# A change to a kernel

A Trainium2 kernel in raw Bass. Each change is traced through the code before it is run; then its result is given, and at the end why.

## The inputs

From the reference program:

~~~python
D_MODEL = 1024
BATCH = 1
SEQ = 1024
DEPTH = 1
MLA_HEADS = 8
QK_NOPE_DIM = 128
QK_ROPE_DIM = 64
V_HEAD_DIM = 128
Q_LORA_RANK = 384
KV_LORA_RANK = 256
MLA_WIDTH = MLA_HEADS * V_HEAD_DIM
QK_HEAD_DIM = QK_NOPE_DIM + QK_ROPE_DIM
ROPE_THETA = 10000.0
ATTN_BLOCK = 128
SSM_HEAD_DIM = 64
SSM_HEADS = 16
SSM_WIDTH = SSM_HEADS * SSM_HEAD_DIM
SSM_GROUPS = 2
SSM_STATE = 128
CONV_WIDTH = 4
CHUNK = 128
CONV_CH = SSM_WIDTH + 2 * SSM_GROUPS * SSM_STATE
MIX_WIDTH = MLA_WIDTH + SSM_WIDTH
IN_SPLITS = (Q_LORA_RANK, KV_LORA_RANK + QK_ROPE_DIM, MLA_WIDTH, CONV_CH, SSM_HEADS, SSM_WIDTH)
IN_WIDTH = sum(IN_SPLITS)
DEEPNORM_ALPHA = (2.0 * DEPTH) ** 0.25
DEEPNORM_BETA = (8.0 * DEPTH) ** -0.25
RMS_EPS = 1e-6
LN_EPS = 1e-5
kernel_name = "hybrid_mla_ssd_parallel_heads_deepnorm_adaln"
_drawn_inputs = setup_inputs
def setup_inputs(seed: int = 0) -> dict:
    key = jax.random.key(seed)
    ks = jax.random.split(key, 20)
    f32 = jnp.float32
    n = lambda k, shape, s: jax.random.normal(k, shape, f32) * s
    L = DEPTH
    dt0 = jnp.exp(jax.random.uniform(ks[12], (L, SSM_HEADS), f32, math.log(1e-3), math.log(1e-1)))
    return {
        "x": jax.random.normal(ks[0], (BATCH, SEQ, D_MODEL), f32),
        "c": jax.random.normal(ks[1], (BATCH, D_MODEL), f32),
        "positions": jnp.broadcast_to(jnp.arange(SEQ, dtype=jnp.int32), (BATCH, SEQ)),
        "w_ada": n(ks[2], (L, D_MODEL, 3 * D_MODEL), 0.5 * D_MODEL ** -0.5),
        "b_ada": n(ks[3], (L, 3 * D_MODEL), 0.02),
        "w_in": n(ks[4], (L, D_MODEL, IN_WIDTH), D_MODEL ** -0.5),
        "q_norm_g": 1.0 + n(ks[5], (L, Q_LORA_RANK), 0.05),
        "w_qb": n(ks[6], (L, Q_LORA_RANK, MLA_HEADS * QK_HEAD_DIM), Q_LORA_RANK ** -0.5),
        "kv_norm_g": 1.0 + n(ks[7], (L, KV_LORA_RANK), 0.05),
        "w_kvb": n(ks[8], (L, KV_LORA_RANK, MLA_HEADS * (QK_NOPE_DIM + V_HEAD_DIM)), KV_LORA_RANK ** -0.5),
        "conv_w": n(ks[9], (L, CONV_WIDTH, CONV_CH), CONV_WIDTH ** -0.5),
        "conv_b": n(ks[10], (L, CONV_CH), 0.02),
        "dt_bias": dt0 + jnp.log(-jnp.expm1(-dt0)),
        "a_log": jnp.log(jax.random.uniform(ks[13], (L, SSM_HEADS), f32, 1.0, 16.0)),
        "d_skip": 1.0 + n(ks[14], (L, SSM_HEADS), 0.1),
        "ssm_norm_g": 1.0 + n(ks[15], (L, SSM_WIDTH), 0.05),
        "w_out": n(ks[16], (L, MIX_WIDTH, D_MODEL), DEEPNORM_BETA * MIX_WIDTH ** -0.5),
        "ln_g": 1.0 + n(ks[17], (L, D_MODEL), 0.05),
        "ln_b": n(ks[18], (L, D_MODEL), 0.02),
    }
def setup_inputs(seed=0):
    import zlib
    import numpy as np
    out = dict(_drawn_inputs(seed))
    spreads = {}
    factors = {'b_ada': 5.685,
     'q_norm_g': 8.0,
     'w_qb': 4.023,
     'kv_norm_g': 8.0,
     'conv_b': 8.0,
     'd_skip': 5.303,
     'ssm_norm_g': 6.446,
     'ln_b': 2.909}
    for name, (base, spread) in spreads.items():
        noise = np.random.default_rng([zlib.crc32(name.encode()), seed]).standard_normal(out[name].shape)
        drawn = base * np.exp(spread * noise) if base else spread * noise
        out[name] = __import__('jax').numpy.asarray(drawn.astype(out[name].dtype))
    for name, factor in factors.items():
        out[name] = (out[name] * factor).astype(out[name].dtype)
    return out
~~~

## The kernel

This version passes the check below. Parts that the changes do not touch are left out, as marked.

~~~python
from contextlib import ExitStack
import numpy as np
import concourse.bass as bass
from concourse import mybir
F32 = mybir.dt.float32
F32R = mybir.dt.float32r
I32 = mybir.dt.int32
ALU = mybir.AluOpType
ACT = mybir.ActivationFunctionType
AX = mybir.AxisListType
P = 128
D = 1024
S = 1024
KT = D // P
HB = 512
NHALF = S // HB
HEADS = 8
ROPE = 64
QW = 192
QLT = 3
KLT = 2
LAT = QLT + KLT
SSM_H = 16
NST = 8
CONVT = 12
TAPS = 4
CHUNKS = S // P
W_KV_ROPE = 640
W_ZATT = 704
W_XBC = 1728
W_DT = 3264
W_ZSSM = 3280
Z_ATT0 = 5
Z_SSM0 = 13
C_CONVW, C_CONVB, C_QG, C_KVG, C_SG, NVEC = 24, 72, 84, 87, 89, 97
ALPHA = 2.0 ** 0.25
RMS_EPS = 1e-6
LN_EPS = 1e-5
SCALE = 192.0 ** -0.5
NEG = -1.0e30
MAGIC = 12582912.0
# ... lines 42 to 44 left out
RT = 4
RING = 4
TURNED = (0, 1, 2, 3, 4, 6, 8, 10)
DT0, AC0 = 64, 96
B0 = 64
R_HI, R_LO, R_SEL, NROPEC = 4, 5, 6, 14
def build_layer(nc, x, c, pos, w_ada, b_ada, w_in, qg, w_qb, kvg, w_kvb, conv_w, conv_b, dt_bias,
                a_log, d_skip, ssmg, w_out, ln_g, ln_b, const_in, out):
    scr = nc.dram_tensor("proj_scratch", [21, P, S], F32).ap()
    scy = nc.dram_tensor("ssm_scratch", [NST, P, S], F32).ap()
    scg = nc.dram_tensor("ssm_gated_scratch", [NST, P, S], F32).ap()
    sco = nc.dram_tensor("attn_scratch", [HEADS, P, S], F32).ap()
    ctx = ExitStack()
    with ctx:
        def at(offset, spec):
            made = []
            for name, shape, dt in spec:
                made.append(nc.alloc_sbuf_tensor_at(name, shape, dt, offset=offset))
                offset += -(-int(np.prod(shape[1:])) * 4 // 32) * 32
            return made, offset
        def sem(name):
            return ctx.enter_context(nc.semaphore(name))
        base = -(-nc.sbuf_base // 64) * 64
        (ident, ones, mask_qk, mask_ls, colv, modc, gate_b, dsk, dsr, dtb, alg, ccol, rcst, selc, small), end_c = at(base, [
            ("ident", [P, P], F32), ("ones", [P, P], F32), ("mask_qk", [P, P], F32), ("mask_ls", [P, P], F32),
            ("colv", [P, NVEC], F32), ("modc", [P, 16], F32), ("gate_b", [P, D], F32), ("dsk", [P, NST], F32), ("dsr", [P, SSM_H], F32),
            ("dtb", [P, 1], F32), ("alg", [P, 1], F32), ("ccol", [P, KT], F32), ("rcst", [P, NROPEC], F32), ("selc", [P, 8], F32R),
            ("small", [P, 32], F32)])
# ... lines 73 to 108 left out
        MX, OW = HB * 4, D * 4
# ... lines 110 to 115 left out
        (res, lgb, lbb, yn, bns, gm), e = at(reg_b + 28 * 1024, [
            ("res", [P, CHUNKS, D], F32), ("lgb", [P, D], F32), ("lbb", [P, D], F32), ("yn", [P, RT, D], F32),
            ("bns", [P, CHUNKS, 24], F32), ("gm", [P, RT, D], F32)])
        assert e <= ta_at
        bank = [ctx.enter_context(nc.psum_tensor(f"bank{i}", [P, 2, HB], F32)) for i in range(4)]
        def bk(i):
            return bank[i // 2][:, i % 2, :]
        FIRST = (2, 3, 0, 1, 4, 5, 6, 7, 8, 9)
        def unit_at(u, h):
            return FIRST.index(u) if isinstance(h, int) and h == 0 else u
        def unit_bank(u, h):
            if isinstance(h, int) and h == 0:
                return bk(4 + FIRST.index(u) % 4)
            return bk(6) if u in (1, 3) else bk(7)
        HW_PART = (slice(0, 768), slice(768, 1280))
# ... lines 131 to 225 left out
        sr_inverse = sem("sr_inverse")
        mx_in = [sem(f"mx_in{q}") for q in range(RING)]
        mx_norm = sem("mx_norm")
        ow_in = [sem(f"ow_in{q}") for q in range(RING)]
        gated_mixed = sem("gated_mixed")
        e_hi = sem("e_hi")
        e_split = sem("e_split")
        o_mm = sem("o_mm")
        bank_done = sem("bank_done")
        left_done = sem("left_done")
        res_ready = sem("res_ready")
        res_in = sem("res_in")
        ln_in = sem("ln_in")
        rs_ready = sem("rs_ready")
        norm_ready = sem("norm_ready")
        root_ln = sem("root_ln")
        stat_ready = sem("stat_ready")
        var_ready = sem("var_ready")
        gain_ready = sem("gain_ready")
        y_final = sem("y_final")
        y_final_pool = sem("y_final_pool")
        done = [sem(f"out_stored{q}") for q in range(RT)]
        block = ctx.enter_context(nc.Block())
        class Chain:
            def __init__(self, eng, s):
                self.eng, self.s, self.n, self.base = eng, s, 0, 0
            def link(self, ins):
                ins.then_inc(self.s, 1)
                self.n += 1
                self.eng.wait_ge(self.s, self.base + self.n)
            def loop(self, i, per):
                self.start, self.per = self.n, per
                self.base, self.n = self.start + per * i, 0
            def end(self, count):
                assert self.n == self.per, (self.n, self.per)
                self.base, self.n = 0, self.start + self.per * count
        RIGHT, LEFT = slice(HB, D), slice(0, HB)
        def dt_columns(w):
            return w[:, 0, :, ROPE:P].rearrange("p k (r h) -> p k r h", h=16)
        def u_low(eng, k):
            eng.wait_ge(uf_ready, k + 1)
            return eng.tensor_tensor(ul[:, k, :], uf[:, k % 2, :], uh[:, k, :].bitcast(F32), ALU.subtract)
        def rope_sum(eng, h):
            eng.wait_ge(qr_swapped, 32 * h + 32)
            eng.tensor_tensor(ta[:], ta[:], tb[:], ALU.add).then_inc(qr_sum, 1)
        def rope_low(eng, b, h):
            qr = hd[b][4]
            eng.wait_ge(qr_hi, h + 1)
            eng.tensor_tensor(qr[64:128, :], ta[64:128, :], qr[64:128, :].bitcast(F32),
                              ALU.subtract).then_inc(qr_ready, 1)
        w3 = w_in[0].rearrange("(k p) n -> p k n", p=P)
        @block.sync
        def _(sp):
            sp.dma_start(ccol[:], c[0].rearrange("(p t) -> p t", t=KT)).then_inc(c_in, 16)
            def vectors():
                for dst, src in (
                    (vrow[0:24], b_ada[0].rearrange("(t p) -> t p", p=P)),
                    (vrow[24:72], conv_w[0].rearrange("k (j p) -> (k j) p", p=P)),
                    (vrow[72:84], conv_b[0].rearrange("(t p) -> t p", p=P)),
                    (vrow[84:87], qg[0].rearrange("(t p) -> t p", p=P)),
                    (vrow[87:89], kvg[0].rearrange("(t p) -> t p", p=P)),
                    (vrow[89:97], ssmg[0].rearrange("(t p) -> t p", p=P)),
                ):
                    sp.dma_start(dst, src).then_inc(vec_in, 16)
            def small_inputs():
                for dst, src in (
                    (gate_b[:], b_ada[0, 2 * D:3 * D].partition_broadcast(P)),
                    (dsr[:], d_skip[0].partition_broadcast(P)),
                    (rcst[:], const_in),
                    *[(dst[o:o + 16], src[0].rearrange("(h a) -> h a", a=1))
                      for dst, src in ((dtb, dt_bias), (alg, a_log)) for o in range(DT0, P, 16)],
                ):
                    sp.dma_start(dst, src).then_inc(small_in, 16)
# ... lines 299 to 314 left out
            def address(v):
                return v if isinstance(v, int) else sp.snap(v)
            def load_tile(p, col, wait):
                src = w3[:, :, bass.ds(address(col), P)]
                if wait is not None:
                    sp.wait_ge(w_split, wait)
                sp.dma_start(wraw[:, p], src).then_inc(w_in_sem[p], 16)
            def store_z(tile, p, i):
                dst = scr[bass.ds(address(i), 1)]
                sp.wait_ge(proj_evac, tile)
                sp.dma_start(dst, ost[:, p, :]).then_inc(z_out[p], 16)
            def store_y(i):
                col = address(i * P)
                sp.wait_ge(y_evac, 4 * i + 4)
                sp.dma_start(scy[:, :, bass.ds(col, P)].rearrange("j p l -> p j l"), xd[:]).then_inc(y_out, 16)
# ... lines 330 to 370 left out
            def latent(t):
                sp.wait_ge(w_split, 33 + t if t < 2 else 34)
                if t >= 2:
                    sp.wait_ge(lat_split, t - 1)
                sp.dma_start(wraw[:, t % 2], scr[t].rearrange("p (k n) -> p k n", n=P)).then_inc(lat_in[t % 2], 16)
# ... lines 376 to 391 left out
            def swap_q(h):
                sp.wait_ge(hp_evac, 2 if isinstance(h, int) and h == 0 else 10 * h + 4)
                sp.dma_start(tb[0:64], ta[64:128]).then_inc(qr_swapped, 16)
                sp.dma_start(tb[64:128], ta[0:64]).then_inc(qr_swapped, 16)
            swap_q(0)
            def mixed_and_weights(n):
                q, half, kt = n % RING, n // 16, n % 16
                if n >= RING:
                    sp.wait_ge(e_split, 2 * (n - RING) + 2)
                sp.dma_start(owr[q][:], w_out[0, kt * P:(kt + 1) * P, :]).then_inc(ow_in[q], 16)
                if kt == HEADS - 1:
                    sp.wait_ge(o_out, 16 * HEADS)
                src = sco[kt] if kt < HEADS else scg[kt - HEADS]
                sp.dma_start(mxr[q][:], src[:, half * HB:(half + 1) * HB]).then_inc(mx_in[q], 16)
# ... lines 406 to 428 left out
            def store_rows(s):
                sp.wait_ge(y_final, s + 1)
                sp.wait_ge(y_final_pool, s + 1)
                sp.dma_start(out[0, s * P:(s + 1) * P, :], yn[:, s % RT, :]).then_inc(done[s % RT], 16)
            head_weights(1, 1)
            head_io(0, True)
            with sp.Fori(1, HEADS - 2) as h:
                head_io(h, True)
            head_io(HEADS - 2, True)
            head_io(HEADS - 1, False)
            for n in range(4, 32):
                mixed_and_weights(n)
                if n == 8:
                    sp.wait_ge(pv_ready, 2 * HEADS)
                    sp.dma_start(res[:], x[0].rearrange("(s p) d -> p s d", p=P)).then_inc(res_in, 16)
                    sp.dma_start(lgb[:], ln_g[0].partition_broadcast(P)).then_inc(ln_in, 16)
                    sp.dma_start(lbb[:], ln_b[0].partition_broadcast(P)).then_inc(ln_in, 16)
                if 26 <= n < 30:
                    store_rows(n - 26)
            for s in range(RT, CHUNKS - 1):
                store_rows(s)
            for ready, r in ((y_final_pool, RIGHT), (y_final, LEFT)):
                sp.wait_ge(ready, CHUNKS)
                sp.dma_start(out[0, S - P:S, r], yn[:, RT - 1, r]).then_inc(done[RT - 1], 16)
            for q in range(RT):
                sp.wait_ge(done[q], 48 if q == RT - 1 else 32)
        @block.gpsimd
        def _(pool):
            ch = Chain(pool, poolc)
            ch.link(pool.memset(ident[:], 0.0))
            pool.affine_select(ident[:], ident[:], pattern=[[-1, P]], compare_op=ALU.not_equal, fill=1.0,
                               base=0, channel_multiplier=1).then_inc(consts, 1)
            ch.link(pool.memset(mask_qk[:], 0.0))
            pool.affine_select(mask_qk[:], mask_qk[:], pattern=[[-1, P]], compare_op=ALU.is_ge, fill=NEG,
                               base=0, channel_multiplier=1).then_inc(consts, 1)
            ch.link(pool.memset(mask_ls[:], 0.0))
            pool.affine_select(mask_ls[:], mask_ls[:], pattern=[[1, P]], compare_op=ALU.is_ge, fill=NEG,
                               base=0, channel_multiplier=-1).then_inc(consts, 1)
            pool.memset(ones[:], 1.0).then_inc(consts, 1)
            def split_tile(p, tile):
                pool.wait_ge(w_hi, tile + 1)
                pool.tensor_tensor(wl[:, p], wraw[:, p], wh[:, p].bitcast(F32), ALU.subtract).then_inc(w_split, 1)
            pool.wait_ge(w_hi, 1)
            pool.tensor_tensor(wl[:, 0, :, 0:ROPE], wraw[:, 0, :, 0:ROPE], wh[:, 0, :, 0:ROPE].bitcast(F32), ALU.subtract)
            pool.tensor_tensor(dt_columns(wl), wraw[:, 0, :, ROPE:ROPE + 16].unsqueeze(2).to_broadcast([P, KT, 4, 16]),
                               dt_columns(wh).bitcast(F32), ALU.subtract).then_inc(w_split, 1)
            split_tile(1, 1)
            for k in range(KT - 2):
# ... lines 477 to 493 left out
            def weights_low(h, part):
                r = HW_PART[part]
                pool.wait_ge(hw_hi, 2 * h + part + 1)
                pool.tensor_tensor(hwl[:, r], hwr[:, r], hwh[:, r].bitcast(F32), ALU.subtract).then_inc(hw_split, 1)
            for t in range(LAT):
                if t == 2:
# ... lines 500 to 503 left out
                pool.tensor_tensor(lo, wraw[:, t % 2].rearrange("p k n -> p (k n)"), hi.bitcast(F32),
                                   ALU.subtract).then_inc(lat_split, 1)
            def ssm_tile(h, g):
                pool.wait_ge(y_in, 16 * h + 16)
                pool.wait_ge(zy_in, 16 * h + 16)
                pool.tensor_tensor(rl[:, 1, :], rl[:, 1, :], rl[:, 0, :], ALU.mult).then_inc(yg_ready, 1)
                pool.wait_ge(yg_ready, h + 1)
                ch.link(pool.tensor_tensor(rl[:, 0, :], rl[:, 1, :], rl[:, 1, :], ALU.mult))
                pool.tensor_tensor(sqa[:, g, :], sqa[:, g, :], rl[:, 0, :], ALU.add).then_inc(sqa_ready, 1)
            def rope_query(b, h):
                rope_sum(pool, h)
                rope_low(pool, b, h)
                pool.wait_ge(qr_ready, h + 1)
            def gain_right(s):
                pool.wait_ge(norm_ready, s + 1)
                v = yn[:, s % RT, RIGHT]
                ch.link(pool.tensor_tensor(v, v, lgb[:, RIGHT], ALU.mult))
                pool.tensor_tensor(v, v, lbb[:, RIGHT], ALU.add).then_inc(y_final_pool, 1)
            def beside_head(h, b):
                weights_low(h + 1, 1)
                ssm_tile(h, 0 if not isinstance(h, int) else h // 4)
                rope_query(1 - b, h + 1)
                if not (isinstance(h, int) and h == HEADS - 2):
                    weights_low(h + 2, 0)
            weights_low(1, 0)
            pool.wait_ge(y_evac, 4 * CHUNKS)
            ch.link(pool.memset(sqa[:], 0.0))
            ch.loop(0, 2)
            with pool.Fori(0, 2) as pair:
                ch.base, ch.n = ch.start + 2 * pair, 0
                for b in range(2):
                    beside_head(2 * pair + b, b)
            ch.end(2)
            for h in range(4, 7):
                beside_head(h, h % 2)
            ssm_tile(7, 1)
            pool.wait_ge(ln_in, 32)
            for s in range(CHUNKS - 1):
                gain_right(s)
            pool.wait_ge(gain_ready, 1)
            v = yn[:, RT - 1, RIGHT]
            pool.tensor_tensor(v, v, lbb[:, RIGHT], ALU.add).then_inc(y_final_pool, 1)
        @block.tensor
        def _(pe):
            def three(dst, ah, al, bh, bl, start, stop):
                pe.matmul(dst, ah, bh, start=start, stop=False)
                pe.matmul(dst, ah, bl, start=False, stop=False)
                return pe.matmul(dst, al, bh, start=False, stop=stop)
            pe.wait_ge(consts, 4)
            def modulation(k):
                pe.wait_ge(ada_acc, k + 1)
                for part in range(2):
                    mm = pe.matmul(bk(6)[:, 2 * k + part:2 * k + part + 1], acc[:, k % 2, part * P:(part + 1) * P],
                                   ones[:, 0:1], start=True, stop=True)
                mm.then_inc(mod_mm, 1)
            def x_transposes(k):
                pe.wait_ge(x_in[k], 16)
                if k >= 1:
                    pe.wait_ge(uf_ready, k)
                for s in range(CHUNKS):
                    m = pe.transpose(bk(4 + s // 4)[:, (s % 4) * P:(s % 4 + 1) * P],
                                     xin[:, s, k * P:(k + 1) * P], ident[:])
                m.then_inc(xt_ready, 1)
            def proj_mm(p, n, k, start, stop):
                r = slice(n * HB, (n + 1) * HB)
                return three(bk(2 * p + n), wh[:, p, k, :], wl[:, p, k, :],
                             uh[:, k, r], ul[:, k, r], start, stop)
# ... lines 571 to 589 left out
            def proj_tile(p, tile):
                pe.wait_ge(w_split, tile + 1)
                for n in range(NHALF):
                    pe.wait_ge(proj_evac, 2 * tile + n - 3)
                    for k in range(KT):
                        mm = proj_mm(p, n, k, k == 0, k == KT - 1)
                    mm.then_inc(proj_ready, 1)
# ... lines 597 to 628 left out
            def acum_rows(r, c):
                if r == 0:
                    pe.wait_ge(bd_ready, c + 1)
                    pe.wait_ge(xdt_ready, c + 1)
                if r >= 2:
                    pe.wait_ge(arg_ready, 4 * c + r - 1)
                for i in range(2):
                    j = 2 * r + i
                    mm = pe.matmul(bk(4 + r % 2)[:, 2 * i * P:2 * (i + 1) * P], selc[:, j:j + 1].to_broadcast([P, P]),
                                   bd[:].rearrange("p q l -> p (q l)"), start=True, stop=True)
                mm.then_inc(acb_ready, 1)
# ... lines 640 to 657 left out
                def fill(count):
                    for _ in range(count):
                        p, n, part = next(parts)
                        proj_part(p, n, part, 2 * c + 18 + p)
# ... lines 662 to 697 left out
            def head_proj(u, b, h):
# ... lines 699 to 707 left out
                elif u >= 4:
                    pe.wait_ge(hp_evac, max(u - 3, 8 if u >= 8 else 0))
                bk7 = unit_bank(u, h)
                n = u % 2
# ... lines 712 to 747 left out
            def turn_probs(i, h):
                pe.wait_ge(p_ready, 8 * h + i + 1)
                for t0 in range(0, i + 1, 4):
                    n = TURNED[i] + t0 // 4
                    if not (isinstance(h, int) and h == 0 and n < 2):
                        pe.wait_ge(pt_split, 12 * h + n - 1)
                    for t in range(t0, min(i + 1, t0 + 4)):
                        mm = pe.transpose(bk(4 + n % 2)[:, (t - t0) * P:(t - t0 + 1) * P],
                                          prob[:, i % 2, t * P:(t + 1) * P], ident[:])
                    mm.then_inc(pt_ready, 1)
# ... lines 758 to 770 left out
            def gated_sum(u):
                if u == 0:
                    pe.wait_ge(sqa_ready, HEADS)
                    pe.wait_ge(hp_evac, 10 * HEADS)
                else:
                    pe.wait_ge(sr_copied, u)
                pe.matmul(bk(7), ones[:], sqa[:, u // 2, (u % 2) * HB:(u % 2 + 1) * HB], start=True,
                          stop=True).then_inc(sr_mm, 1)
# ... lines 779 to 854 left out
        def _(act):
# ... lines 856 to 877 left out
            def high(p, arrived, tile):
                act.wait_ge(w_in_sem[p], arrived)
                if not isinstance(tile, int) or tile >= 2:
                    act.wait_ge(proj_ready, 2 * tile - 2)
                act.activation(wh[:, p], wraw[:, p], ACT.Copy).then_inc(w_hi, 1)
            def evac(tile, p, dst):
                for n in range(NHALF):
                    act.wait_ge(proj_ready, 2 * tile + n + 1)
                    act.activation(dst[:, n * HB:(n + 1) * HB], bk(2 * p + n), ACT.Copy).then_inc(proj_evac, 1)
# ... lines 887 to 889 left out
            for n in range(NHALF):
                r = slice(n * HB, (n + 1) * HB)
                act.wait_ge(proj_ready, 4 * 0 + 1 + n)
                act.activation(dtv[DT0:P, r], bk(n)[DT0:P], ACT.Identity,
                               bias=dtb[DT0:P]).then_inc(dt_v, 1)
                act.activation(ost[0:ROPE, 0, r], bk(n)[0:ROPE], ACT.Copy).then_inc(proj_evac, 1)
            evac(1, 1, qk[:, 0, :])
            act.activation(small[DT0:P, 0:1], alg[DT0:P], ACT.Exp)
            act.wait_ge(dt_abs, 1)
            ch.link(act.activation(dtw[DT0:P], dtw[DT0:P], ACT.Exp))
            act.activation(dtw[DT0:P], dtw[DT0:P], ACT.Ln, bias=1.0).then_inc(dt_log, 1)
            for t in range(2, 6):
                evac(t, t % 2, qk[:, t - 1, :])
# ... lines 903 to 913 left out
            def conv_tile(j, p, free, before):
                if free:
                    act.wait_ge(conv_done, j - 1)
                evac(j + 6, p, xr[:, p, 3:3 + S])
                high(p, 16 * (j // 2 + 5) + (16 if p == 0 else 0), j + 8)
                if before is not None:
                    act.wait_ge(conv_done, j)
                    act.activation(cx[:, before, :], cx[:, before, :], ACT.Silu).then_inc(silu_done, 1)
# ... lines 922 to 924 left out
            for g in range(2):
                act.activation(rb[:, g, :], bank[2 + g][:].rearrange("p a b -> p (a b)"), ACT.Sqrt,
                               bias=rcst[:, 3:4], scale=1.0 / (384, 256)[g]).then_inc(root_ready, 1)
            with act.Fori(1, 6) as j2:
                for p in range(2):
# ... lines 930 to 938 left out
            def z_half(i, p, n):
                act.wait_ge(proj_ready, 4 * i + 36 + 2 * p + n + 1)
                if n == 0:
                    act.wait_ge(z_out[p], 16 * i + 16)
                act.activation(ost[:, p, n * HB:(n + 1) * HB], bk(2 * p + n), ACT.Silu).then_inc(proj_evac, 1)
            def exp_rows(r, c):
                act.wait_ge(acb_ready, 4 * c + r + 1)
                act.activation(exa[:, r % 2, :], bk(4 + r % 2), ACT.Exp).then_inc(exa_ready, 1)
            def exp_decay(r, c):
                act.wait_ge(arg_ready, 4 * c + r + 1)
                act.activation(dec[:, r % 2, :], dec[:, r % 2, :], ACT.Exp).then_inc(dec_ready, 1)
# ... lines 950 to 983 left out
            def weights_high(h, part):
                r = HW_PART[part]
                if part == 0:
                    act.wait_ge(hw_in, 64 * h + 64)
                if not isinstance(h, int) or h > 0:
                    act.wait_ge(hp_ready, 10 * h - (6, 2)[part])
                act.activation(hwh[:, r], hwr[:, r], ACT.Copy).then_inc(hw_hi, 1)
            def latent_high(t):
                hi = qlh[:, t, :] if t < QLT else ckh[:, t - QLT, :]
                act.wait_ge(lat_in[t % 2], 16 * (t // 2 + 1))
                act.activation(hi, wraw[:, t % 2].rearrange("p k n -> p (k n)"), ACT.Copy).then_inc(lat_hi, 1)
# ... lines 995 to 1014 left out
            def qr_high(b, h):
                act.wait_ge(qr_sum, h + 1)
                act.activation(hd[b][4][:], ta[:], ACT.Copy).then_inc(qr_hi, 1)
            def probs(i, b, h):
                act.wait_ge(s_max, 8 * h + i + 1)
                if not (isinstance(h, int) and h == 0 and i < 2):
                    act.wait_ge(pt_ready, 12 * h + (-2, 0, 1, 2, 3, 4, 6, 8)[i])
                n = (i + 1) * P
                act.activation(prob[:, i % 2, 0:n], bank[i % 2][:].rearrange("p a b -> p (a b)")[:, 0:n], ACT.Exp,
                               bias=small[:, 8 + i % 2:9 + i % 2], scale=SCALE,
                               accum_out=small[:, 12 + i % 2:13 + i % 2]).then_inc(exp_done, 1)
            def turned_high(i, h):
                for t0 in range(0, i + 1, 4):
                    n = TURNED[i] + t0 // 4
                    w = min(i + 1, t0 + 4) - t0
                    act.wait_ge(pt_ready, 12 * h + n + 1)
                    if n == 4:
                        act.wait_ge(pv_ready, 2 * h + 1)
                    if n == 0 and not (isinstance(h, int) and h == 0):
                        act.wait_ge(pv_ready, 2 * h)
                    act.activation(pth[:, t0:t0 + w, (i % 4) * P:(i % 4 + 1) * P],
                                   bk(4 + n % 2)[:, 0:w * P].rearrange("p (t q) -> p t q", q=P),
                                   ACT.Copy).then_inc(pt_hi, 1)
            def gated_copy(u):
                act.wait_ge(sr_mm, u + 1)
                act.activation(rs[:, u // 2, (u % 2) * HB:(u % 2 + 1) * HB], bk(7), ACT.Identity, bias=rcst[:, 3:4],
                               scale=1.0 / HB).then_inc(sr_copied, 1)
            def out_high(n):
                q = n % RING
                if n == 0:
                    act.wait_ge(hp_ready, 10 * HEADS)
                if n == 3:
                    act.wait_ge(pv_ready, 2 * HEADS - 2)
                if n >= RING:
                    m = n - RING
                    if m % 16 == 15:
                        act.wait_ge(bank_done, RT)
                    else:
                        act.wait_ge(o_mm, m - m // 16 + 1)
                act.wait_ge(ow_in[q], 16 * (n // RING + 1))
                act.activation(owh[q][:], owr[q][:], ACT.Copy).then_inc(e_hi, 1)
                act.wait_ge(mx_in[q], 16 * (n // RING + 1))
                if n % 16 >= HEADS:
                    act.wait_ge(mx_norm, 8 * (n // 16) + n % 16 - 7)
                act.activation(mxh[q][:], mxr[q][:], ACT.Copy).then_inc(e_hi, 1)
# ... lines 1060 to 1085 left out
                if u not in (2, 3):
                    hi_part(u, 0, 0)
            weights_high(1, 1)
            head(0, 0, True)
            with act.Fori(0, 2) as hp:
                head(2 * hp + 1, 1, True)
                head(2 * hp + 2, 0, True)
            head(5, 1, True)
            head(6, 0, True, False)
            head(7, 1, False)
            for u in range(4):
                gated_copy(u)
            def gated_root():
                act.wait_ge(sr_inverse, 4)
                act.activation(rs[:].rearrange("p g s -> p (g s)"), rs[:].rearrange("p g s -> p (g s)"), ACT.Sqrt
                               ).then_inc(rs_ready, 1)
            def deviation(s):
                act.wait_ge(stat_ready, s + 1)
                act.activation(bns[:, s, 16:17], bns[:, s, 13:14], ACT.Sqrt, bias=small[:, 20:21]).then_inc(root_ln, 1)
            def centred(s):
                act.wait_ge(var_ready, s + 1)
                if s >= RT:
                    act.wait_ge(done[s % RT], 16)
                for r in ((slice(0, D),) if s < CHUNKS - 1 else (RIGHT, LEFT)):
                    act.activation(yn[:, s % RT, r], res[:, s, r], ACT.Identity, bias=bns[:, s, 18:19],
                                   scale=bns[:, s, 17:18]).then_inc(norm_ready, 1)
            for n in range(4, 32):
                out_high(n)
                if n == 7:
                    gated_root()
                if 20 <= n < 24:
                    deviation(n - 20)
                if 21 <= n < 25:
                    centred(n - 21)
            for s in range(RT, CHUNKS):
                deviation(s)
                centred(s)
        @block.vector
        def _(dve):
            ch = Chain(dve, dvec)
            dve.memset(small[:, 20:21], LN_EPS)
            dve.wait_ge(c_in, 16)
            def scaled_sum(dst, w):
                ch.link(dve.tensor_scalar(dst, w(0), ccol[:, 0:1], None, ALU.mult))
                for t in range(1, KT):
                    ins = dve.scalar_tensor_tensor(dst, w(t), ccol[:, t:t + 1], dst, ALU.mult, ALU.add)
                    if t < KT - 1:
                        ch.link(ins)
                return ins
            for k in range(KT):
                dve.wait_ge(ada_in[k % 4], 32 * (k // 4 + 1))
                if k >= 2:
                    dve.wait_ge(mod_mm, k - 1)
                scaled_sum(acc[:, k % 2, :], lambda t, k=k: wada[:, k % 4, t, :]).then_inc(ada_acc, 1)
                if k == 0:
                    dve.wait_ge(colv_mm, 1)
                    ch.link(dve.tensor_copy(colv[:], bk(7)[:, 0:NVEC]))
                    dve.tensor_scalar(colv[:, 8:16], colv[:, 8:16], 1.0, None, ALU.add).then_inc(colv_ready, 1)
            for k in (KT - 2, KT - 1):
                u_low(dve, k).then_inc(u_split_last, 1)
            dve.wait_ge(w_hi, 3)
            dve.wait_ge(w_split, 2)
            dve.tensor_tensor(wl[:, 0], wraw[:, 0], wh[:, 0].bitcast(F32), ALU.subtract).then_inc(w_split, 1)
            ch.link(dve.memset(cx[:, 12, :], 0.0))
            dve.wait_ge(small_in, 16 * 11)
# ... lines 1151 to 1159 left out
            for k in range(CHUNKS):
                r = slice(k * P, (k + 1) * P)
                dve.tensor_tensor_scan(cx[AC0:AC0 + 16, 12, r], ones[d16, 0:P], dtv[d16, r], 0.0, ALU.mult, ALU.add)
                dve.tensor_tensor_scan(twice[:, r], ones[AC0:P, 0:P], dtv[AC0:P, r], 0.0, ALU.mult,
                                       ALU.add).then_inc(dt_done, 1)
            dve.wait_ge(dt_done, CHUNKS)
            ch.link(dve.tensor_copy(ach[rows], twice))
# ... lines 1167 to 1187 left out
            dve.wait_ge(kr_swapped, 32)
            dve.tensor_tensor(ropex, ropex, ropes, ALU.add).then_inc(kr_sum, 1)
            dve.wait_ge(krh_ready, 1)
            dve.tensor_tensor(krl[:], ropex, krh[:].bitcast(F32), ALU.subtract).then_inc(kr_ready, 1)
            dve.wait_ge(kr_ready, 1)
            dve.wait_ge(gate_mm, 1)
# ... lines 1194 to 1201 left out
            ch.link(dve.tensor_tensor(sqs, qk[:, 4, :], qk[:, 4, :], ALU.mult))
            dve.tensor_tensor(rb[:, 1, :], rb[:, 1, :], sqs, ALU.add).then_inc(sq_ready, 1)
            for p in range(2):
                ch.link(dve.memset(xr[:, p, 0:3], 0.0))
            def conv(j, p, taps, bias, dst):
                dve.wait_ge(proj_evac, 2 * j + 14)
                ch.link(dve.tensor_scalar(dst, xr[:, p, 3:3 + S], taps(3), bias, ALU.mult, ALU.add))
                for k in (2, 1):
                    ch.link(dve.scalar_tensor_tensor(dst, xr[:, p, k:k + S], taps(k), dst, ALU.mult, ALU.add))
                dve.scalar_tensor_tensor(dst, xr[:, p, 0:S], taps(0), dst, ALU.mult, ALU.add).then_inc(conv_done, 1)
            for j in range(2):
                conv(j, j, lambda k, j=j: colv[:, C_CONVW + 12 * k + j:C_CONVW + 12 * k + j + 1],
# ... lines 1214 to 1234 left out
            def ssd_round(r, c):
# ... lines 1236 to 1241 left out
                dve.tensor_tensor(cdv[:, 1, 4 * r:4 * r + 4], bk(4 + r % 2)[:, P - 1:HB:P],
                                  bdt[:, AC0 - DT0 + 4 * r:AC0 - DT0 + 4 * r + 4], ALU.subtract).then_inc(arg_ready, 1)
                dve.tensor_copy(cdv[:, 0, 4 * r:4 * r + 4], exa[:, r % 2, P - 1:HB:P])
                if r >= 2:
# ... lines 1246 to 1253 left out
            def y_out_round(r, c):
                dve.wait_ge(y_ready, 4 * c + r + 1)
                if r == 0:
                    dve.wait_ge(xd_ready, c + 1)
                v = bk(6 + r % 2)[:, 0:2 * P].rearrange("p (j l) -> p j l", j=2)
                dve.tensor_tensor(xd[:, 2 * r:2 * r + 2, :], v, xd[:, 2 * r:2 * r + 2, :], ALU.add).then_inc(y_evac, 1)
            def chunk(c, more):
                dve.tensor_copy(stg[:], cx[:, :, bass.ds(c * P, P)]).then_inc(stage_ready, 1)
# ... lines 1262 to 1300 left out
            def lo_part(u, b, h):
# ... lines 1302 to 1307 left out
                if u < 2:
                    dve.tensor_tensor(qnl[:, r], unit_bank(u, h), qnh[:, r].bitcast(F32), ALU.subtract).then_inc(hp_evac, 1)
                elif u < 4:
                    dve.wait_ge(hp_ready, 10 * h + unit_at(u, h) + 1)
# ... lines 1312 to 1314 left out
                elif u < 6:
                    dve.tensor_tensor(knl[:, r], unit_bank(u, h), knh[:, r].bitcast(F32), ALU.subtract).then_inc(hp_evac, 1)
                elif u >= 8:
                    t = 4 * (u - 8)
                    dve.tensor_tensor(vl[:, t:t + 4, :], unit_bank(u, h).rearrange("p (t v) -> p t v", v=P),
                                      vh[:, t:t + 4, :].bitcast(F32), ALU.subtract).then_inc(hp_evac, 1)
            def row_max(i, h):
                dve.wait_ge(s_ready, 8 * h + i + 1)
                v = bank[i % 2][:].rearrange("p a b -> p (a b)")
                ch.link(dve.tensor_tensor(v[:, i * P:(i + 1) * P], v[:, i * P:(i + 1) * P], mask_qk[:], ALU.add))
                ch.link(dve.tensor_reduce(small[:, 4 + i % 2:5 + i % 2], v[:, 0:(i + 1) * P], AX.X, ALU.max))
                if not (isinstance(h, int) and h == 0 and i < 2):
                    dve.wait_ge(exp_done, 8 * h + i - 1)
                dve.tensor_scalar(small[:, 8 + i % 2:9 + i % 2], small[:, 4 + i % 2:5 + i % 2], -SCALE, None,
                                  ALU.mult).then_inc(s_max, 1)
            def normalise(i, h):
                dve.wait_ge(exp_done, 8 * h + i + 1)
                ch.link(dve.reciprocal(small[:, 16 + i % 2:17 + i % 2], small[:, 12 + i % 2:13 + i % 2]))
                n = (i + 1) * P
                dve.tensor_scalar(prob[:, i % 2, 0:n], prob[:, i % 2, 0:n], small[:, 16 + i % 2:17 + i % 2], None,
                                  ALU.mult).then_inc(p_ready, 1)
            def turned_low(i, h):
                for t0 in range(0, i + 1, 4):
                    n = TURNED[i] + t0 // 4
                    w = min(i + 1, t0 + 4) - t0
                    dve.wait_ge(pt_hi, 12 * h + n + 1)
                    q = slice((i % 4) * P, (i % 4 + 1) * P)
                    dve.tensor_tensor(ptl[:, t0:t0 + w, q], bk(4 + n % 2)[:, 0:w * P].rearrange("p (t q) -> p t q", q=P),
                                      pth[:, t0:t0 + w, q].bitcast(F32), ALU.subtract).then_inc(pt_split, 1)
            def gate_out(g, h):
                dve.wait_ge(pv_ready, 2 * h + g + 1)
                if g == 0:
                    dve.wait_ge(z_in, 16 * h + 16)
                    if not isinstance(h, int) or h > 0:
                        dve.wait_ge(o_out, 16 * h)
                r = slice(g * HB, (g + 1) * HB)
                dve.tensor_tensor(ob[:, r], bk(6), zs[:, r], ALU.mult).then_inc(o_ready, 1)
            def gated_inverse(u):
                dve.wait_ge(sr_copied, u + 1)
                v = rs[:, u // 2, (u % 2) * HB:(u % 2 + 1) * HB]
                dve.reciprocal(v, v).then_inc(sr_inverse, 1)
            def out_low(n):
                q, half, kt = n % RING, n // 16, n % 16
# ... lines 1358 to 1365 left out
                dve.wait_ge(e_hi, 2 * n + 1)
                dve.tensor_tensor(owl[q][:], owr[q][:], owh[q][:].bitcast(F32), ALU.subtract).then_inc(e_split, 1)
                dve.wait_ge(e_hi, 2 * n + 2)
                dve.tensor_tensor(mxl[q][:], mxr[q][:], mxh[q][:].bitcast(F32), ALU.subtract).then_inc(e_split, 1)
            def head(h, b, fill):
                normalise(0, h)
# ... lines 1372 to 1405 left out
            ch.end(3)
            head(7, 1, False)
            def gated(s, r=slice(0, D)):
                return dve.tensor_tensor(gm[:, s % RT, r], bank[s % RT][:].rearrange("p a b -> p (a b)")[:, r],
                                         gate_b[:, r], ALU.mult)
            def residual(s, r=slice(0, D)):
                return dve.scalar_tensor_tensor(res[:, s, r], res[:, s, r], ALPHA, gm[:, s % RT, r], ALU.mult, ALU.add)
            def half_statistics(s, half):
                ch.link(dve.bn_stats(bns[:, s, 6 * half:6 * half + 6], res[:, s, (LEFT, RIGHT)[half]]))
            def statistics(s):
                dve.bn_aggr(bns[:, s, 12:14], bns[:, s, 0:12]).then_inc(stat_ready, 1)
            def scales(s):
                dve.wait_ge(root_ln, s + 1)
                ch.link(dve.reciprocal(bns[:, s, 17:18], bns[:, s, 16:17]))
                dve.scalar_tensor_tensor(bns[:, s, 18:19], bns[:, s, 12:13], -1.0, bns[:, s, 17:18], ALU.mult,
                                         ALU.mult).then_inc(var_ready, 1)
            def gain(s):
                v = yn[:, s % RT, LEFT]
                if s < CHUNKS - 1:
                    dve.wait_ge(norm_ready, s + 1)
                else:
                    w = yn[:, s % RT, RIGHT]
                    dve.wait_ge(norm_ready, CHUNKS)
                    dve.tensor_tensor(w, w, lgb[:, RIGHT], ALU.mult).then_inc(gain_ready, 1)
                    dve.wait_ge(norm_ready, CHUNKS + 1)
                ch.link(dve.tensor_tensor(v, v, lgb[:, LEFT], ALU.mult))
                dve.tensor_tensor(v, v, lbb[:, LEFT], ALU.add).then_inc(y_final, 1)
            for n in range(4, 32):
                if n < 8:
                    gated_inverse(n - 4)
                out_low(n)
                if n == 18:
                    dve.wait_ge(gate_ready, 1)
                    for s in range(RT):
                        dve.wait_ge(bank_done, s + 1)
                        gated(s).then_inc(res_ready, 1)
                    dve.wait_ge(res_in, 16)
                    dve.wait_ge(res_ready, RT)
                    for s in range(RT):
                        residual(s).then_inc(gated_mixed, 1)
                    dve.wait_ge(gated_mixed, RT)
                    dve.wait_ge(ln_in, 32)
                if 20 <= n < 24:
                    half_statistics(n - 20, 0)
                    half_statistics(n - 20, 1)
                    statistics(n - 20)
                if 21 <= n < 25:
                    scales(n - 21)
                if 22 <= n < 26:
                    gain(n - 22)
            for s in range(RT, CHUNKS):
                if s < CHUNKS - 1:
                    dve.wait_ge(bank_done, s + 1)
                    ch.link(gated(s))
                    ch.link(residual(s))
                    half_statistics(s, 0)
                    half_statistics(s, 1)
                else:
                    dve.wait_ge(left_done, 1)
                    ch.link(gated(s, LEFT))
                    ch.link(residual(s, LEFT))
                    half_statistics(s, 0)
                    dve.wait_ge(bank_done, s + 1)
                    ch.link(gated(s, RIGHT))
                    ch.link(residual(s, RIGHT))
                    half_statistics(s, 1)
                statistics(s)
                if RT < s < CHUNKS - 1:
                    gain(s - 1)
                scales(s)
            gain(CHUNKS - 2)
            gain(CHUNKS - 1)
_INS = ["x", "c", "positions", "w_ada", "b_ada", "w_in", "q_norm_g", "w_qb", "kv_norm_g", "w_kvb", "conv_w", "conv_b",
        "dt_bias", "a_log", "d_skip", "ssm_norm_g", "w_out", "ln_g", "ln_b"]
def constants():
    half = ROPE // 2
    inv = (np.float32(1.0) / np.power(np.float32(10000.0), np.arange(half, dtype=np.float32) / np.float32(half))).astype(np.float32)
    phase = np.repeat([np.pi / 2, np.pi / 2, np.pi, 0.0], half)
    t = np.zeros((P, NROPEC), np.float32)
    t[:, 0], t[:, 1], t[:, 2], t[:, 3] = np.tile(inv, 4), phase, phase / (2 * np.pi), RMS_EPS
    t[0:16, R_HI], t[16:32, R_HI], t[16:32, R_LO] = 1.0, -1.0, 1.0
    for j in range(8):
        for block in range(2):
            head = 2 * j + block
            t[[32 * block + head, 32 * block + 16 + head], R_SEL + j] = 1.0
    return t
def kernel(**inputs):
    import concourse.bacc as bacc
    from concourse.bass_utils import run_bass_kernel_spmd
    nc = bacc.Bacc("TRN2", target_bir_lowering=False, num_devices=1)
    arrays, args = {}, []
    for name in _INS:
        a = np.ascontiguousarray(inputs[name])
        arrays[f"in_{name}"] = a
        args.append(nc.dram_tensor(f"in_{name}", a.shape, mybir.dt.from_np(a.dtype), kind="ExternalInput").ap())
    arrays["in_constants"] = constants()
    args.append(nc.dram_tensor("in_constants", [P, NROPEC], F32, kind="ExternalInput").ap())
    args.append(nc.dram_tensor("out_0", [1, S, D], F32, kind="ExternalOutput").ap())
# ... lines 1504 to 1507 left out
~~~

## The check

Each version is built for the chip and then run in the instruction-level simulator with its race detector on. The run must end, and the outputs must be finite and agree with the reference within bounds. A version can fail by a data race, a semaphore race, a deadlock, NaN or inf, wrong values, a read of memory that it has not written, or a refusal by the build. The simulator fills memory that was never written with NaN and refuses most reads of bytes that still belong to an earlier tile. The race detector takes semaphore waits and drains, with what follows from them, as order. Queue order serves between TensorE's matmuls and transposes, except in the row-tile case below; on another engine it does not order a compute instruction's write after an earlier compute instruction's read, whatever the distance. It also counts as data races, when nothing orders them, two engines on one PSUM bank and 32-partition quadrant, reads included; two matmuls from different row tiles of one tiling mode into one bank and quadrant; and two Pool instructions in which different Q7 cores both read or both write the same 16 partitions, the cores being counted from each operand's start partition. A wait on an engine's compute instruction covers its earlier compute instructions. Most reads of SBUF or PSUM bytes last written under another tensor's name are refused, padding included.

## Change 1, to the kernel above

~~~diff
--- before.py
+++ after.py
@@ -241,7 +241,6 @@
         root_ln = sem("root_ln")
         stat_ready = sem("stat_ready")
         var_ready = sem("var_ready")
-        gain_ready = sem("gain_ready")
         y_final = sem("y_final")
         y_final_pool = sem("y_final_pool")
         done = [sem(f"out_stored{q}") for q in range(RT)]
@@ -447,7 +446,7 @@
                     store_rows(n - 26)
             for s in range(RT, CHUNKS - 1):
                 store_rows(s)
-            for ready, r in ((y_final_pool, RIGHT), (y_final, LEFT)):
+            for ready, r in ((y_final, LEFT), (y_final_pool, RIGHT)):
                 sp.wait_ge(ready, CHUNKS)
                 sp.dma_start(out[0, S - P:S, r], yn[:, RT - 1, r]).then_inc(done[RT - 1], 16)
             for q in range(RT):
@@ -540,9 +539,6 @@
             pool.wait_ge(ln_in, 32)
             for s in range(CHUNKS - 1):
                 gain_right(s)
-            pool.wait_ge(gain_ready, 1)
-            v = yn[:, RT - 1, RIGHT]
-            pool.tensor_tensor(v, v, lbb[:, RIGHT], ALU.add).then_inc(y_final_pool, 1)
         @block.tensor
         def _(pe):
             def three(dst, ah, al, bh, bl, start, stop):
@@ -1101,14 +1097,14 @@
                                ).then_inc(rs_ready, 1)
             def deviation(s):
                 act.wait_ge(stat_ready, s + 1)
-                act.activation(bns[:, s, 16:17], bns[:, s, 13:14], ACT.Sqrt, bias=small[:, 20:21]).then_inc(root_ln, 1)
+                v = 19 if s == CHUNKS - 1 else 13
+                act.activation(bns[:, s, v + 3:v + 4], bns[:, s, v:v + 1], ACT.Sqrt, bias=small[:, 20:21]).then_inc(root_ln, 1)
             def centred(s):
                 act.wait_ge(var_ready, s + 1)
                 if s >= RT:
                     act.wait_ge(done[s % RT], 16)
-                for r in ((slice(0, D),) if s < CHUNKS - 1 else (RIGHT, LEFT)):
-                    act.activation(yn[:, s % RT, r], res[:, s, r], ACT.Identity, bias=bns[:, s, 18:19],
-                                   scale=bns[:, s, 17:18]).then_inc(norm_ready, 1)
+                act.activation(yn[:, s % RT, :], res[:, s, :], ACT.Identity, bias=bns[:, s, 18:19],
+                               scale=bns[:, s, 17:18]).then_inc(norm_ready, 1)
             for n in range(4, 32):
                 out_high(n)
                 if n == 7:
@@ -1119,7 +1115,8 @@
                     centred(n - 21)
             for s in range(RT, CHUNKS):
                 deviation(s)
-                centred(s)
+                if s < CHUNKS - 1:
+                    centred(s)
         @block.vector
         def _(dve):
             ch = Chain(dve, dvec)
@@ -1421,15 +1418,27 @@
                                          ALU.mult).then_inc(var_ready, 1)
             def gain(s):
                 v = yn[:, s % RT, LEFT]
-                if s < CHUNKS - 1:
-                    dve.wait_ge(norm_ready, s + 1)
-                else:
-                    w = yn[:, s % RT, RIGHT]
-                    dve.wait_ge(norm_ready, CHUNKS)
-                    dve.tensor_tensor(w, w, lgb[:, RIGHT], ALU.mult).then_inc(gain_ready, 1)
-                    dve.wait_ge(norm_ready, CHUNKS + 1)
+                dve.wait_ge(norm_ready, s + 1)
                 ch.link(dve.tensor_tensor(v, v, lgb[:, LEFT], ALU.mult))
                 dve.tensor_tensor(v, v, lbb[:, LEFT], ALU.add).then_inc(y_final, 1)
+            def last_tile(s):
+                for k, (ready, value, r) in enumerate(((left_done, 1, LEFT), (bank_done, s + 1, RIGHT))):
+                    dve.wait_ge(ready, value)
+                    ch.link(gated(s, r))
+                    ch.link(residual(s, r))
+                    ch.link(dve.bn_stats(bns[:, s, 6 * k:6 * k + 6], res[:, s, r]))
+                    if k == 0:
+                        gain(s - 1)
+                dve.bn_aggr(bns[:, s, 18:20], bns[:, s, 0:12]).then_inc(stat_ready, 1)
+                dve.wait_ge(stat_ready, s + 1)
+                dve.wait_ge(done[s % RT], 16)
+                for r, ready in ((LEFT, y_final), (RIGHT, y_final_pool)):
+                    v = yn[:, s % RT, r]
+                    ch.link(dve.scalar_tensor_tensor(v, res[:, s, r], bns[:, s, 18:19], lgb[:, r], ALU.subtract, ALU.mult))
+                    if r == LEFT:
+                        dve.wait_ge(root_ln, s + 1)
+                        ch.link(dve.reciprocal(bns[:, s, 23:24], bns[:, s, 22:23]))
+                    dve.scalar_tensor_tensor(v, v, bns[:, s, 23:24], lbb[:, r], ALU.mult, ALU.add).then_inc(ready, 1)
             for n in range(4, 32):
                 if n < 8:
                     gated_inverse(n - 4)
@@ -1453,28 +1462,17 @@
                     scales(n - 21)
                 if 22 <= n < 26:
                     gain(n - 22)
-            for s in range(RT, CHUNKS):
-                if s < CHUNKS - 1:
-                    dve.wait_ge(bank_done, s + 1)
-                    ch.link(gated(s))
-                    ch.link(residual(s))
-                    half_statistics(s, 0)
-                    half_statistics(s, 1)
-                else:
-                    dve.wait_ge(left_done, 1)
-                    ch.link(gated(s, LEFT))
-                    ch.link(residual(s, LEFT))
-                    half_statistics(s, 0)
-                    dve.wait_ge(bank_done, s + 1)
-                    ch.link(gated(s, RIGHT))
-                    ch.link(residual(s, RIGHT))
-                    half_statistics(s, 1)
+            for s in range(RT, CHUNKS - 1):
+                dve.wait_ge(bank_done, s + 1)
+                ch.link(gated(s))
+                ch.link(residual(s))
+                half_statistics(s, 0)
+                half_statistics(s, 1)
                 statistics(s)
-                if RT < s < CHUNKS - 1:
+                if s > RT:
                     gain(s - 1)
                 scales(s)
-            gain(CHUNKS - 2)
-            gain(CHUNKS - 1)
+            last_tile(CHUNKS - 1)
 _INS = ["x", "c", "positions", "w_ada", "b_ada", "w_in", "q_norm_g", "w_qb", "kv_norm_g", "w_kvb", "conv_w", "conv_b",
         "dt_bias", "a_log", "d_skip", "ssm_norm_g", "w_out", "ln_g", "ln_b"]
 def constants():
~~~

### Trace

1. The hunks, in order.
 - The `gain_ready` semaphore is removed.
 - sp: the last two stores swap order. LEFT now follows `y_final`, and RIGHT follows `y_final_pool`.
 - Pool: the last add on `yn[:, 3, RIGHT]` goes, along with its wait on `gain_ready` and its increment of `y_final_pool`.
 - ACT `deviation`: for s = 7 it reads `bns` column 19 and writes column 22.
 - ACT `centred`: one full-width activation, called only for s = 0..6.
 - DVE `gain`: the special branch for s = 7 is gone.
 - DVE `last_tile`: new. It touches `gm`, `res`, `bns`, `yn` slot 3, `bank[3]`, and increments `stat_ready`, `y_final` and `y_final_pool`.
 - DVE tail loop: runs s = 4..6, then `last_tile(7)`.

2. Is any use of `gain_ready` left over? Its increment was in the old `gain`, and its wait was in Pool. Both are removed together with the declaration, so no printed line names it.

3. Do the `norm_ready` counts hold? ACT now increments it once each for s = 0..6, seven in all. Pool's `gain_right(s)` waits for s+1, at most 7. DVE `gain(s)` waits for at most 7, in `gain(6)`. Nothing waits for 8 or 9 any longer.

4. Can the tail deadlock?
 - DVE at s = 6 runs `statistics(6)` (stat_ready 7), `gain(5)`, then `scales(6)`, which waits `root_ln` 7 and gives `var_ready` 7.
 - ACT runs `deviation(6)`, then `centred(6)`, which waits `var_ready` 7 and `done[2]` 16, then `deviation(7)`, which waits `stat_ready` 8.
 - `last_tile(7)` waits `left_done` 1, works on LEFT, and calls `gain(6)`, which needs `norm_ready` 7. That comes from `centred(6)`, which depends on nothing in the last tile.
 - DVE then waits `bank_done` 8, gives `stat_ready` 8, and waits `done[3]` 16. That is `store_rows(3)`, which needs `y_final` 4 and `y_final_pool` 4, both from earlier tiles. `root_ln` 8 follows from `stat_ready` 8.
 - No cycle appears.

5. Are the `bns` columns right for s = 7? The tile is `[P, CHUNKS, 24]`. `bn_stats` fills 0:6 and 6:12. `bn_aggr` writes 18:20, mean in 18 and variance in 19. ACT with v = 19 reads 19:20 and writes 22:23. DVE writes the reciprocal to 23:24. All stay inside 24 columns, and each is written before it is read. The mean is read after `dve.wait_ge(stat_ready, s + 1)`, the root after `root_ln` 8, and the reciprocal after `ch.link`. `scales(7)` no longer runs, so 18 is not overwritten.

6. Is the arithmetic right? The first op is (res − mean)·g. The second is that value times 1/std, plus b. This equals ((res − mean)/std)·g + b. The epsilon enters through `bias=small[:, 20:21]`. `r == LEFT` compares slices by value, so the reciprocal is made once, in the first trip, and the second trip reuses it. Pointer scalars are [P, 1] fp32 in SBUF, and all tensors start at partition 0. The values agree.

7. Is `yn` slot 3 free when DVE writes it? Tile 3 was written by ACT, DVE (LEFT) and Pool (RIGHT), then read by `store_rows(3)`. The store waits `y_final` 4 and `y_final_pool` 4, and DVE waits `done[3]` 16, the full count of that DMA. The final stores add 32 more, but sp issues them only after `y_final` 8, which follows DVE's wait. So 16 can only be tile 3's store, and the end wait of 48 is still reached.

8. Is PSUM access safe? `gated(7, LEFT)` reads bank 6 after `left_done`, and `gated(7, RIGHT)` reads bank 7 after `bank_done` 8. These are the same waits and halves as the removed branch. `gm` slot 3 was last read by `residual(3)`, awaited through `gated_mixed` 4. The PE side in `out_rows` is left out, but its signals are not changed here.

9. Who increments `y_final_pool` now? Pool's `gain_right(s)` ends with `.then_inc(y_final_pool, 1)` for s = 0..6: seven increments. `last_tile` ends its RIGHT trip with `.then_inc(ready, 1)`, where ready is `y_final_pool`: an eighth increment, from DVE. The waiter is sp: `sp.wait_ge(y_final_pool, s + 1)` in `store_rows(s)` for s up to 6, then 8 at the end. Can DVE's increment arrive while Pool still owes some?

10. Everything that precedes DVE's increment:
 - `done[3]` 16 brings in the store of tile 3, hence Pool's first four increments.
 - `norm_ready` 7 brings ACT's `centred(6)`. That waits `done[2]` 16, giving Pool's tiles 0..2 only.
 - `root_ln` 8 brings ACT's `deviation(7)`, which waits only for DVE's `stat_ready`.
 - `bank_done` 8 and `left_done` come from the output matmuls, with no printed wait on Pool's gain beyond tiles 0..3.

 Pool's `gain_right(4)`, `(5)` and `(6)` are thus unordered with DVE's increment. The removed Pool wait on `gain_ready` formerly put the eighth increment behind them on Pool's own queue.

11. Followed by numbers: Pool has finished tiles 0..5, so the semaphore is 6. DVE finishes tile 7 RIGHT, and it becomes 7. sp's `wait_ge(y_final_pool, 7)` in `store_rows(6)` passes on DVE's increment, and the DMA reads `yn[:, 2, :]` while Pool may still be writing `yn[:, 2, RIGHT]`. Does the companion wait `y_final` 7 help? No, it covers DVE's LEFT half only. The waits for 5 and 6 are exposed likewise. The final wait for 8 is sound, since it needs all eight. The wait for 4 is sound too, by step 10.

12. Could ordinary timing hide it? DVE has about two more elementwise groups to do after `gain(6)`, so Pool probably finishes first in one run. That is likelihood, not order. The check counts a wait that different increments can meet, and no semaphore edge excludes it. Engines are independent and order each other only through semaphores.

13. Weighing: deadlock, column layout, values, slot reuse and PSUM all close. What remains is `y_final_pool` being raised by both Pool and DVE with no order between Pool's fifth to seventh increments and DVE's, while sp waits for 5, 6 and 7. The data race on `yn` slot 2 follows only on a schedule where DVE overtakes Pool, whereas the ambiguity of the semaphore exists on every schedule. The forecast is a semaphore race.

Verdict before the run: it fails with a semaphore race (chance of passing: 10 in 100).

### Result

The version failed with a semaphore race.

~~~text
SemaphoreRace: DVE (I-6868) increments semaphore 233:y_final_pool from 7 to 8 and is not ordered after SP (I-615)'s wait for it >= 5, which can be met by Pool (I-890) (incremented it to 5) and also by this update: on hardware the wait may pass after either.
~~~

## Trying a fix

Step 10 found this: DVE's I-6868, the RIGHT increment of `y_final_pool` from 7 to 8, is unordered with Pool's I-890, which made it 5 for SP's I-615. The repair keeps that count to Pool alone and puts DVE's RIGHT half on `y_final`, which only DVE raises.

~~~diff
--- before.py
+++ after.py
@@ -447,6 +447,6 @@
             for s in range(RT, CHUNKS - 1):
                 store_rows(s)
-            for ready, r in ((y_final, LEFT), (y_final_pool, RIGHT)):
-                sp.wait_ge(ready, CHUNKS)
+            for count, r in ((CHUNKS, LEFT), (CHUNKS + 1, RIGHT)):
+                sp.wait_ge(y_final, count)
                 sp.dma_start(out[0, S - P:S, r], yn[:, RT - 1, r]).then_inc(done[RT - 1], 16)
             for q in range(RT):
@@ -1433,5 +1433,5 @@
                 dve.wait_ge(stat_ready, s + 1)
                 dve.wait_ge(done[s % RT], 16)
-                for r, ready in ((LEFT, y_final), (RIGHT, y_final_pool)):
+                for r in (LEFT, RIGHT):
                     v = yn[:, s % RT, r]
                     ch.link(dve.scalar_tensor_tensor(v, res[:, s, r], bns[:, s, 18:19], lgb[:, r], ALU.subtract, ALU.mult))
@@ -1439,5 +1439,5 @@
                         dve.wait_ge(root_ln, s + 1)
                         ch.link(dve.reciprocal(bns[:, s, 23:24], bns[:, s, 22:23]))
-                    dve.scalar_tensor_tensor(v, v, bns[:, s, 23:24], lbb[:, r], ALU.mult, ALU.add).then_inc(ready, 1)
+                    dve.scalar_tensor_tensor(v, v, bns[:, s, 23:24], lbb[:, r], ALU.mult, ALU.add).then_inc(y_final, 1)
             for n in range(4, 32):
                 if n < 8:
~~~

`y_final_pool` now ends at 7, raised by Pool alone, and the printed waits on it stop at 7. `y_final` reaches 7 in `gain(6)`, 8 with LEFT and 9 with RIGHT, all from DVE; the `ch.link` wait between the halves orders 9 after 8. The new risk is a miscount, which would deadlock sp, but 8 and 9 match. A second fault hidden in the new tail remains possible, though its columns and slot waits recount correctly. Chance of passing: 90 in 100.

The patched version passed the check.

The patch cures the fault in the simulator (the patched version was not run on a chip). The run confirms `y_final` at 8 for LEFT and 9 for RIGHT. It gives up nothing: the two last stores stay separate and in the change's order, and no wait is added. No other printed place needs mending. The forecast's "a miscount, which would deadlock sp" holds only for a count set too high; one set too low would let a store go early.

## Why change 1 failed

The rule behind the message: a wait for at least a count races with an increment that it did not count when that increment is ordered neither after the wait nor after the increments counted, and can meet the wait in place of one of them. Before the change, Pool did the last add itself, after `pool.wait_ge(gain_ready, 1)`, so all eight increments came from Pool. A chip could be harmed: `store_rows` could send a RIGHT half that Pool is still writing. Such a wrong store was not run.

The trace in hindsight. The forecast was right. Steps 9 and 10 decided it, and what they find holds. Only the last sentence of step 10 credits the wrong line: the eighth increment stood behind the others because Pool's own add made it, while the wait on `gain_ready` ordered that add after DVE's multiply. Step 11's numbers are one possible schedule; in the run Pool had made all seven of its increments before DVE's update. The message settles the doubt in step 12: an order that ordinary timing gives does not satisfy the check. The patched version supports steps 4 to 8, since it keeps the `bns` columns, the arithmetic and the waits on `done[3]`, for the simulator only. Step 8 and the `bank_done` part of step 10 lean on matmul code that is left out.

To carry over. When a piece of work moves to another engine but keeps incrementing the old engine's semaphore, list every wait on that semaphore and check that the new increment is ordered, for each wait that does not count it, after that wait or after the increments which that wait counts; if not, add such an order or count it on a semaphore that only the new engine raises.
